# A change to a kernel

A Trainium2 kernel in Tile. Each change is traced through the code before it is run; then its result is given, and at the end why.

## The inputs

From the reference program:

~~~python
D_MODEL = 1024
BATCH = 1
SEQ = 256
DEPTH = 2
CHUNK = 64
N_A_LAYERS = DEPTH // 2
N_B_LAYERS = DEPTH - N_A_LAYERS
SSM_EXPAND = 2
D_INNER = SSM_EXPAND * D_MODEL
SSM_HEAD_DIM = 64
SSM_HEADS = D_INNER // SSM_HEAD_DIM
SSM_GROUPS = 8
SSM_HEADS_PER_GROUP = SSM_HEADS // SSM_GROUPS
D_STATE = 128
D_CONV = 4
CONV_DIM = D_INNER + 2 * SSM_GROUPS * D_STATE
D_IN_PROJ = 2 * D_INNER + 2 * SSM_GROUPS * D_STATE + SSM_HEADS
DT_MIN = 1e-3
DT_MAX = 1e-1
SB_HEADS = 16
SB_HEAD_DIM = D_MODEL // SB_HEADS
SB_WIDTH = SB_HEADS * SB_HEAD_DIM
Q_BLOCK = 128
D_FF = 4 * D_MODEL
DEEPNORM_ALPHA = (2 * DEPTH) ** 0.25
DEEPNORM_BETA = (8 * DEPTH) ** -0.25
LN_EPS = 1e-5
RMS_EPS = 1e-5
DEPTH_2 = 1
H_A = 8
HD_A = 64
W_A = H_A * HD_A
MOBA_BLOCK = 256
MOBA_TOPK = 3
Q_CHUNK = 64
NUM_BUCKETS = 32
MAX_EXACT = NUM_BUCKETS // 2
MAX_DISTANCE = 128
H_B = 4
HD_B = 128
W_B = H_B * HD_B
CONV_K = 4
DN_CHUNK = 64
N_GROUPS = 4
EXPERTS_PER_GROUP = 8
TOPK_IN_GROUP = 2
D_FF_EXPERT = 256
def setup_inputs(seed=0):
    out = dict(first_inputs(seed))
    for name, value in second_inputs(seed + 1).items():
        if name != "x":
            out[name + "_2"] = value
    return out
def setup_inputs(seed=0):
    import zlib
    import numpy as np
    out = dict(_drawn_inputs(seed))
    spreads = {}
    factors = {'ssm_conv_b': 3.473,
     'rel_bias_2': 3.225,
     'final_norm_w_2': 7.716,
     'norm1_w_2': 8.0,
     'norm2_w_2': 5.204,
     'b_mod_2': 3.135,
     'onorm_w_2': 8.0,
     'b_rg_2': 8.0,
     'b_re_2': 45.626}
    for name, (base, spread) in spreads.items():
        noise = np.random.default_rng([zlib.crc32(name.encode()), seed]).standard_normal(out[name].shape)
        drawn = base * np.exp(spread * noise) if base else spread * noise
        out[name] = jnp.asarray(drawn.astype(out[name].dtype))
    for name, factor in factors.items():
        out[name] = (out[name] * factor).astype(out[name].dtype)
    return out
~~~

## The kernel

This version passes the check below. Parts that the changes do not touch are left out, as marked.

~~~python
import math
from contextlib import ExitStack
import numpy as np
import concourse.bass as bass
import concourse.tile as tile
from concourse import mybir
from concourse._compat import with_exitstack
F32 = mybir.dt.float32
F32R = mybir.dt.float32r
I32 = mybir.dt.int32
AF = mybir.ActivationFunctionType
OP = mybir.AluOpType
AX = mybir.AxisListType
PSUM = bass.MemoryType.PSUM
T = 256
D = 1024
# ... lines 17 to 21 left out
def _pv_layout():
    o = 0
    for name, n in (("cw", 128), ("cb", 32), ("dsk", 16), ("nw", 16), ("dtb", 32), ("alog", 32),
                    ("cw2", 48), ("dtb2", 4), ("alog2", 4), ("onw", 1), ("ln", 64), ("n12", 16),
# ... lines 26 to 30 left out
SLOTS = ["hTl", "hTh"] + [f"e{i}" for i in range(6)] + ["raw"] * 4 + ["e6", "raw", "qk", "vT", "moe", "moe2"]
# ... lines 32 to 43 left out
def lay(i):
# ... lines 45 to 50 left out
    def kblocks(w):
        return np.ascontiguousarray(w.reshape(2, 4, 128, 512).transpose(0, 2, 1, 3).reshape(2, 128, 2048))
# ... lines 53 to 61 left out
    for g in range(8):
        bc = np.concatenate([w[:, 4096 + 128 * g:4096 + 128 * g + 128],
                             w[:, 5120 + 128 * g:5120 + 128 * g + 128]], axis=1)
        blocks.append(fcols(bc, 0))
        blocks.append(fcols(w, 2048 + 256 * g))
        blocks.append(fcols(w, 256 * g))
# ... lines 68 to 83 left out
    put("onw", f(i["onorm_w_2"])[0][:, None])
# ... lines 85 to 100 left out
    for l in range(2):
        w1 = f(i["mlp_w1"])[l]
        a[f"w1_{l}"] = np.concatenate([kblocks(w1[:, :512]), fblocks(w1, range(512, 4096, 256))])
# ... lines 104 to 108 left out
    a["w_sv"] = tblocks(f(i["sb_w_v"]))
    a["w_so"] = tblocks(f(i["sb_w_o"])[0])
    a["w_mod"] = np.ascontiguousarray(
        f(i["w_mod_2"])[0].T.reshape(24, 2, 128, 1024).transpose(0, 2, 1, 3).reshape(24, 128, 2048))
    a["onehot"] = _bucket_onehot()
    j = np.arange(128)
    lvl = np.stack([((j[:, None] // (2 * b) == j[None, :] // (2 * b)) & (j[:, None] % (2 * b) < b)
                     & (j[None, :] % (2 * b) >= b)) for b in (1, 2, 4, 8, 16, 32, 64)], axis=1)
    a["lvl"] = np.ascontiguousarray(lvl.astype(np.float32))
# ... lines 118 to 127 stand in the diff
        w = f(i["w_up_" + n + "_2"])[0]
        a["w_up" + n] = np.ascontiguousarray(np.stack([fcols(w, c, 512) for c in (0, 512)]))
    a["w_bo"] = tblocks(f(i["w_out_2"])[0])
    wg = f(i["w_e_gate_2"])[0].reshape(32, 8, 128, 256)
    wu = f(i["w_e_up_2"])[0].reshape(32, 8, 128, 256)
    gu = np.concatenate([wg, wu], axis=3)
    a["w_gu"] = np.ascontiguousarray(gu.reshape(32, 2, 4, 128, 512).transpose(0, 1, 3, 2, 4).reshape(32, 2, 128, 2048))
    a["w_dn"] = np.ascontiguousarray(
        f(i["w_e_down_2"])[0].reshape(32, 2, 128, 1024).transpose(0, 2, 1, 3).reshape(32, 128, 2048))
    return a
def build(tc, A, out, dbg=None):
    nc = tc.nc
    V, S, G, PE = nc.vector, nc.scalar, nc.gpsimd, nc.tensor
    ctx = ExitStack()
    with ctx:
        consts = ctx.enter_context(tc.tile_pool(name="consts", bufs=1))
        raw = ctx.enter_context(tc.tile_pool(name="raw", bufs=5))
        acts = ctx.enter_context(tc.tile_pool(name="acts", bufs=1))
# ... lines 146 to 157 left out
        def wsp_pool(bufs, side="left"):
            return tc.tile_pool(name="wsp", bufs=bufs, side=side, reuse_waits="tile")
        def wload(src):
            r = raw.tile([128, 2048], F32, name="wraw", tag="wraw")
# ... lines 162 to 165 left out
        def split(r, n=2, pool=(), behind=0, pw=0):
# ... lines 167 to 172 left out
            for u in range(n):
                us = slice(u * 1024, u * 1024 + 1024)
                h = wsp_box[-1].tile([128, 1024], F32R, name="whi", tag="whi")
                l = wsp_box[-1].tile([128, 1024], F32R, name="wlo", tag="wlo")
                his.append(S.activation(h, r[:, us], AF.Copy).ins)
                (G if u in pool else V).tensor_tensor(l, r[:, us], h, op=OP.subtract)
                out.append((h, l))
            es.close()
            return out
        def wsplit(src, pool=(), behind=0, pw=0):
            return split(wload(src), pool=pool, behind=behind, pw=pw)
# ... lines 184 to 189 left out
        def quad(pool):
            a = [pdbl(pool, "acc") for _ in range(2)]
# ... lines 192 to 196 left out
        def mm3(o, ah, al, bh, bl, start, stop):
            mm(o, ah, bh, start, False)
            mm(o, ah, bl, False, False)
            return mm(o, al, bh, False, stop)
        def fm(o, hl, xh, xl, f, k=8):
            n = 8 // k
            wh, wl = (x.rearrange("p (f k m) -> p f k m", k=k, m=128)[:, f % n] for x in hl[f // n])
            for c in range(k):
                mm3(o, wh[:, c], wl[:, c], xh[:, c, :], xl[:, c, :], c == 0, c == k - 1)
        def tm(accs, hl, ah, al, k0, first, last, mt=(0, 1), nt=(0, 1)):
# ... lines 207 to 209 left out
            for m in mt:
                ms = slice(m * 128, m * 128 + 128)
                for j, n in order:
                    wh, wl = hl[j]
                    ns = slice(n * 512, n * 512 + 512)
                    st, en = first and j == 0, last and j == 1
                    o = accs[2 * m + n]
                    mm(o, ah[:, k0 + j, ms], wh[:, ns], st, False)
                    mm(o, ah[:, k0 + j, ms], wl[:, ns], False, False)
                    ins = mm(o, al[:, k0 + j, ms], wh[:, ns], False, en)
            return ins
        def softplus(dst, u, e, s_, q):
            S.activation(e, u, AF.Abs)
            S.activation(e, e, AF.Exp, scale=-1.0)
# ... lines 224 to 244 left out
        def sums(work, bank, n, da, ncs, rs):
            p = bank("cs")
            mm(p[:, 0:n], ic, da[:, 0:n], True, True)
            mm(p[:, n:2 * n], iu, da[:, n:2 * n], True, True)
            mm(p[:, 2 * n:3 * n], ic, da[:, n:2 * n], True, True)
            mm(p[:, 3 * n:4 * n], su, da[:, 0:n], True, True)
            cs = p[:, 0:3 * n].rearrange("p (b n) -> p b n", b=3)
            csr = work.tile([128, 3, n], F32, name="csr", tag="th")
            V.tensor_copy(csr, cs)
            V.tensor_scalar(ncs, cs[:, 0:3:2], -1.0, None, op0=OP.mult)
            V.tensor_copy(rs, p[:, 3 * n:4 * n])
            p = bank("csT")
            for b in range(3):
                PE.transpose(p[:n, b * 128:b * 128 + 128], csr[:, b], ident)
            row = work.tile([n, 384], F32, name="csrow", tag="cbm", bufs=2 if n == 32 else 1)
            V.tensor_copy(row, p[:n, 0:384])
            nc.scalar.dma_start(csd[n], row)
        def spread(work, n, h0, nh, bufs):
            t = work.tile([128, nh, 384], F32, name="bc", tag="bc", bufs=bufs)
            src = csd[n]
            nc.scalar.dma_start(t, bass.AP(tensor=src.tensor, offset=src.offset + h0 * 384,
                                           ap=[[0, 128], [384, nh], [1, 384]]))
            for o in (0, 256):
                G.affine_select(out=t[:, :, o:o + 128], in_=t[:, :, o:o + 128], compare_op=OP.is_ge, fill=-1e30,
                                base=0, pattern=[[0, nh], [1, 128]], channel_multiplier=-1)
            return t
        def decayed(t, h, ncs, rs, hh):
            S.activation(t[:, h, 0:128], t[:, h, 0:128], AF.Exp, bias=ncs[:, 0, hh:hh + 1])
            S.activation(t[:, h, 128:256], t[:, h, 128:256], AF.Exp, bias=rs[:, hh:hh + 1])
            S.activation(t[:, h, 256:384], t[:, h, 256:384], AF.Exp, bias=ncs[:, 1, hh:hh + 1])
        def silu2(work, src, dst):
            th = work.tile([128, T], F32, name="th", tag="th")
            S.activation(th, src, AF.Tanh, scale=0.5)
            V.scalar_tensor_tensor(dst, th, 1.0, src, op0=OP.add, op1=OP.mult)
        def conv(work, pp, cw, cb, dst):
            S.activation(dst, pp, AF.Identity, scale=cw[:, 3:4], bias=cb)
# ... lines 281 to 284 left out
            silu2(work, dst, dst)
# ... lines 286 to 304 left out
        V.tensor_scalar(ic, iu, iu[:, 63:64], None, op0=OP.subtract)
        h_t = acts.tile([128, 2, D], F32, name="h", tag="h")
        def phase_mamba():
            with tc.tile_pool(name="mamba", bufs=2, reuse_waits="tile") as work:
                with tc.tile_pool(name="psm", bufs=4, space=PSUM, reuse_waits="tile") as psm:
                    yh, yl = mamba(work, psm)
                    acc = [pst("acc") for _ in range(4)]
                    for b in range(6):
                        tm(acc, wsplit(A["w_ao"][b]), yh, yl, 2 * b, b == 0, False)
                    return finish_ln(acc, [(wsplit(A["w_ao"][b]), yh, yl, 2 * b) for b in (6, 7)], 0)
        def mamba(work, psm):
            def pacc(name):
                return psm.tile([128, 512], F32, name=name, tag="pa")
# ... lines 318 to 321 left out
            wdt = work.tile([128, 8, 32], F32, name="wdt", tag="th")
            hl0 = [tuple(wsp_box[-1].tile([128, 1024], F32R, name=t, tag=t) for t in ("whi", "wlo")) for _ in range(2)]
            tail = None
            for c in range(0, 8, 2):
                cs, ws = slice(c, c + 2), slice(256 * c % 1024, 256 * c % 1024 + 512)
                with ExitStack() as es:
                    if tail:
                        es.enter_context(tc.issue_after(tail))
                    x0 = nc.sync.dma_start(xT[:, cs], A["xT"][:, cs]).ins
                    with tc.issue_after(x0):
                        tail = nc.sync.dma_start(raw0[:, 256 * c:256 * c + 512], A["w_a"][0][:, 256 * c:256 * c + 512]).ins
                S.activation(xh[:, cs], xT[:, cs], AF.Copy)
                V.tensor_tensor(xl[:, cs], xT[:, cs], xh[:, cs], op=OP.subtract)
                h, l = hl0[c // 4]
                S.activation(h[:, ws], raw0[:, 256 * c:256 * c + 512], AF.Copy)
                V.tensor_tensor(l[:, ws], raw0[:, 256 * c:256 * c + 512], h[:, ws], op=OP.subtract)
            with tc.issue_after(tail):
                nc.sync.dma_start(pv, A["pv"])
                nc.sync.dma_start(wdt, A["w_dt"])
# ... lines 341 to 344 left out
            def dt_chain():
# ... lines 346 to 353 left out
                rest.append(decays(work, pacc, 32, u.rearrange("p b n -> p (b n)"), P("alog", 0, 32), dt, ncs, rs))
# ... lines 355 to 359 left out
            def proj(g):
                hl = hl0 if g == 0 else wsplit(A["w_a"][3 * g], (1,))
                hx = g == 0 and wsplit(A["w_a"][1], (0,1))
                B[g] = work.tile([128, T], F32, name="Bg", tag="Bg")
                C[g] = work.tile([128, T], F32, name="Cg", tag="Cg")
                for j, (dst, ch) in enumerate(((B[g], 16 + g), (C[g], 24 + g))):
                    p = pst("pj")
                    fm(p[:, :T], hl, xh, xl, j)
                    conv(work, p[:, :T], P("cw", 4 * ch, 4), P("cb", ch), dst)
                    yield
                hl = hx or wsplit(A["w_a"][3 * g + 1])
                X[g] = work.tile([128, 2, T], F32, name="Xg", tag="Xg")
                for j in range(2):
                    p = pst("pj")
                    fm(p[:, :T], hl, xh, xl, j)
                    conv(work, p[:, :T], P("cw", 4 * (2 * g + j), 4), P("cb", 2 * g + j), X[g][:, j])
                    yield
                hl = wsplit(A["w_a"][3 * g + 2], (1,) if g else (0, 1))
                Z[g] = work.tile([128, 2, T], F32, name="Zg", tag="Zg")
                for j in range(2):
                    p = pst("pj")
                    fm(p[:, :T], hl, xh, xl, j)
                    silu2(work, p[:, :T], Z[g][:, j])
                    yield
            def ssd(g):
# ... lines 385 to 397 left out
                yield
                W = [bcs.pop((g, j)) for j in range(2)]
                for j in range(2):
# ... lines 401 to 403 left out
                    yield
# ... lines 405 to 407 left out
                yield
# ... lines 409 to 423 left out
                yield
# ... lines 425 to 430 left out
                yield
# ... lines 432 to 436 left out
                S.activation(yh[:, 2 * g:2 * g + 2], yz, AF.Copy)
                V.tensor_tensor(yl[:, 2 * g:2 * g + 2], yz, yh[:, 2 * g:2 * g + 2], op=OP.subtract)
            rest = []
            for k, _ in enumerate(proj(0)):
# ... lines 441 to 444 left out
            with tc.issue_after(his[-1]):
                nc.scalar.dma_start(h_t, A["x"].rearrange("(m p) d -> p m d", p=128))
# ... lines 447 to 457 left out
            for _ in range(3):
# ... lines 459 to 467 left out
            return (acts.tile([128, 8, T], F32R, name="hTh", tag="hTh"),
                    acts.tile([128, 8, T], F32R, name="hTl", tag="hTl"))
        def rows_T(hT, m, n):
# ... lines 471 to 476 left out
            return S.activation(hi, p3, AF.Copy), V.tensor_tensor(lo, p3, hi, op=OP.subtract)
        def ln_half(acc, m, n, res):
            r, s6 = res
            ns = slice(512 * n, 512 * n + 512)
# ... lines 481 to 485 left out
        def ln_tile(acc, g, b, hT, m, idx, mid=None, res=None):
            mv = lnp_box[-1].tile([128, 8], F32, name="mv", tag="mv")
            hs = [slice(0, 512), slice(512, 1024)]
            after = None
            stats = []
            if res is None:
                res = ln_res()
                stats.append(ln_half(acc, m, 0, res))
            stats.append(ln_half(acc, m, 1, res))
# ... lines 495 to 503 left out
            for n in range(2):
                V.scalar_tensor_tensor(r[:, hs[n]], r[:, hs[n]], mv[:, 0:1], g[:, hs[n]],
                                       op0=OP.subtract, op1=OP.mult)
# ... lines 507 to 514 left out
        def turn_rest(hT, after=None):
# ... lines 516 to 521 left out
        def finish_ln(acc, units, idx, make_T=True, post=None):
            with tc.issue_after(his[-5]):
                g, b = brow(A["lnr"][idx], "lg"), brow(A["lnr"][idx + 1], "lb")
            hT = new_hT() if make_T else None
            def tms(m, nt):
                for i_, (hl, ah, al, k0, *mt) in enumerate(units):
                    if not mt or m in mt[0]:
                        out = tm(acc, hl, ah, al, k0, False, i_ == len(units) - 1, (m,), nt)
# ... lines 530 to 549 left out
        def phase_mlp(hT, l):
            with tc.tile_pool(name="mlp", bufs=2, reuse_waits="tile") as work, psd_pool() as psd:
# ... lines 552 to 560 left out
                def up(j):
                    hl = wsplit(A[f"w1_{l}"][j], behind=2 * (j == 2))
                    p = pst("u")
                    for f in range(2):
                        fm(p[:, f * T:f * T + T], hl, hT[0], hT[1], f)
# ... lines 566 to 569 left out
                    S.activation(a_h[j], r2, AF.Copy)
                    V.tensor_tensor(a_l[j], r2, a_h[j], op=OP.subtract)
                    return mark
                hl01 = wsplit(A[f"w1_{l}"][0]) + wsplit(A[f"w1_{l}"][1])
                for j in range(2):
                    new_a(j)
                def utm(m):
                    ms = slice(m * 128, m * 128 + 128)
                    p = pst("u")
                    for k in range(8):
                        wh, wl = (x[:, k % 2 * 512:k % 2 * 512 + 512] for x in hl01[k // 2])
                        last = mm3(p, hT[0][:, k, ms], hT[1][:, k, ms], wh, wl, k == 0, k == 7)
# ... lines 582 to 584 left out
                def turn(m, r):
                    ms = slice(m * 128, m * 128 + 128)
# ... lines 587 to 589 left out
                    for j in range(2):
                        pj = p[:, j * T:j * T + T].rearrange("p (c n) -> p c n", c=2)
                        S.activation(a_h[j][:, :, ms], pj, AF.Copy)
                        V.tensor_tensor(a_l[j][:, :, ms], pj, a_h[j][:, :, ms], op=OP.subtract)
# ... lines 594 to 598 left out
                for j in range(16 - nt):
# ... lines 600 to 602 left out
                    tm(acc, wsplit(A[f"w2_{l}"][j], behind=2 * (j == 0)), a_h[j], a_l[j], 0, j == 0, False)
# ... lines 604 to 613 left out
                units = [(wsplit(A[f"w2_{l}"][j]), a_h[j], a_l[j], 0) for j in range(16 - nt, 16)]
# ... lines 615 to 622 left out
        def mod_fill(work, l):
            crow = brow(A["c"], "crow", work)
            th = work.tile([128, D], F32, name="cth", tag="cth", bufs=1)
            def fill(j):
                if j >= 12:
                    return
                if j == 0:
                    S.activation(th, crow, AF.Tanh, scale=0.5)
                    V.scalar_tensor_tensor(crow, th, 1.0, crow, op0=OP.add, op1=OP.mult)
                    V.tensor_scalar(crow, crow, 0.5, None, op0=OP.mult)
                b = 12 * l + j
                r = wload(A["w_mod"][b])
                for u in range(2):
                    V.scalar_tensor_tensor(th, r[:, u * 1024:u * 1024 + 1024], 1.0, crow, op0=OP.mult, op1=OP.mult,
                                           accum_out=modc[:, 2 * b + u:2 * b + u + 1])
            return fill
        def distance_rows(work):
            oh = work.tile([33, 384], F32, name="oh", tag="boh", bufs=1)
            nc.scalar.dma_start(oh, A["onehot"])
            relx = work.tile([33, 8], F32, name="relx", tag="brx", bufs=1)
            V.memset(relx, -1e30)
            nc.scalar.dma_start(relx[0:32], A["rel"])
            def rows():
# ... lines 646 to 648 left out
                S.activation(bb, p[:8, :384], AF.Copy)
# ... lines 650 to 657 left out
        def stick(work, psd, hT):
# ... lines 659 to 675 left out
            hls = [wsplit(A["w_sv"][b]) for b in range(3)]
            for m in range(2):
                for b in range(3):
                    last = tm(acc, hls[b], hT[0], hT[1], 2 * b, b == 0, False, mt=(m,))
                if m == 0:
                    turn_rest(hT, last)
            tm(acc, wsplit(A["w_sv"][3]), hT[0], hT[1], 6, False, True)
            for m in range(2):
                for n in range(2):
                    S.activation(v[:, m, n * 512:n * 512 + 512], acc[2 * m + n], AF.Copy)
            def proj(b):
                for dst, src, sc in ((qT, "w_sq", 0.125), (kT, "w_sk", 1.0)):
                    hl = wsplit(A[src][b])
                    p = pst("qk")
                    for f in range(2):
                        fm(p[:, f * T:f * T + T], hl, hT[0], hT[1], f)
                        yield
                    S.activation(dst[:, 2 * b:2 * b + 2], p.rearrange("p (c n) -> p c n", c=2), AF.Copy, scale=sc)
            zt, wt = {}, {}
            def score(c):
                z = zt[c] = pdbl(psd, "z")
                for h in range(2):
                    hs = slice(h * 64, h * 64 + 64)
                    mm(z[:, h, 0:256], kT[hs, c, 0:128], qT[hs, c, :], True, False)
                for h in range(2):
                    hs = slice(h * 64, h * 64 + 64)
# ... lines 702 to 706 left out
                S.activation(e, e, AF.Exp, scale=-1.0)
                S.activation(e, e, AF.Ln, bias=1.0)
# ... lines 709 to 723 left out
            def value(c):
# ... lines 725 to 731 left out
                S.activation(oh[:, c], p[:, :T], AF.Copy)
                V.tensor_tensor(ol[:, c], p[:, :T], oh[:, c], op=OP.subtract)
            for b in range(5):
# ... lines 735 to 747 left out
                if b == 4:
                    acc = [pst("acc") for _ in range(2)] + [None] * 2
                    hls = [wsplit(A["w_so"][i]) for i in range(3)]
                    for i in range(3):
                        tm(acc, hls[i], oh, ol, 2 * i, i == 0, False, mt=(0,))
# ... lines 753 to 760 left out
            for i in range(2):
                tm(acc, hls[i], oh, ol, 2 * i, i == 0, False, mt=(1,))
            return finish_ln(acc, [(hls[2], oh, ol, 4, (1,)), (wsplit(A["w_so"][3]), oh, ol, 6, (0, 1))], 4)
# ... lines 764 to 767 left out
        def phase_mod():
# ... lines 769 to 774 left out
            row = lnp_box[-1].tile([48, 128], F32, name="mrow", tag="mrow", bufs=1)
            V.tensor_copy(row, p[:48, :128])
            nc.scalar.dma_start(modr_, row)
        def rms_r(pool, src, n):
            q = pool.tile([128, 8], F32, name="rq", tag="mv")
            for j in range(2):
                js = slice(512 * j, 512 * j + 512)
# ... lines 782 to 786 left out
        def rms_tile(pool, hT, k, m, n):
# ... lines 788 to 790 left out
            ms = slice(m * 128, m * 128 + 128)
            gc, bc = modg[:, 8 * k:8 * k + 8], modc[:, 24 * k:24 * k + 8]
            for q in range(2):
# ... lines 794 to 798 left out
                hi, lo = (x[:, 4 * q:4 * q + 4, ms] for x in hT)
                for c in range(4):
                    j = 4 * q + c
                    pc = p[:, c * 128:c * 128 + 128]
                    if q == 0:
                        V.tensor_scalar(v[:, c], pc, gc[:, j:j + 1], bc[:, j:j + 1], op0=OP.mult, op1=OP.add)
                    else:
                        S.activation(v[:, c], pc, AF.Identity, scale=gc[:, j:j + 1], bias=bc[:, j:j + 1])
                if q == 0:
                    V.tensor_copy(hi, v)
                else:
                    S.activation(hi, v, AF.Copy)
                lo = (V if q + m else G).tensor_tensor(lo, v, hi, op=OP.subtract).ins
            return lo
        def phase_mixer(keep, hT):
            gates = [keep.tile([128, 8, T], F32, name="gates", tag=t) for t in ("gA", "gB")]
            with wsp_pool(4, "right") as w_:
                wsp_box.append(w_)
                with tc.tile_pool(name="mixw", bufs=1, reuse_waits="tile") as work, \
                        tc.tile_pool(name="psm", bufs=4, space=PSUM, reuse_waits="tile") as psm:
                    mhl = branches(keep, work, psm, hT, gates)
                raw2 = ctx.enter_context(tc.tile_pool(name="raw2", bufs=1, reuse_waits="tile"))
                small = ctx.enter_context(tc.tile_pool(name="small", bufs=1, reuse_waits="tile"))
                with tc.tile_pool(name="mixo", bufs=2, reuse_waits="tile") as work, \
                        tc.tile_pool(name="pso", bufs=4, space=PSUM, reuse_waits="tile") as psd:
                    rt = mixer_out(keep, small, work, psd, *mhl[:2])
                    rt.early = mhl[2]
                    return raw2, rt
        def branches(keep, work, psm, hT, gates):
            def pa(name):
                return psm.tile([128, 512], F32, name=name, tag="pa")
            def v4(p):
# ... lines 831 to 850 stand in the diff
            nc.scalar.dma_start(bias, bass.AP(tensor=bd.tensor, offset=bd.offset + 127,
                                              ap=[[8 * 384 - 1, 128], [384, 8], [1, 256]]))
            ncs = work.tile([128, 2, 4], F32, name="ncs2", tag="ncs2")
            rs = work.tile([128, 4], F32, name="rs2", tag="rs2")
# ... lines 855 to 863 stand in the diff
                    mm(p[:16, :T], w16[:, c], hT[0][:, c], c == 0, False)
                    mm(p[:8, :T], w16[:, c, 0:8], hT[1][:, c], False, c == 7)
                baT = work.tile([16, T], F32, name="baT", tag="v_", bufs=2)
                V.tensor_copy(baT, p[:16, :T])
                p = pa("baT")
                for b in range(2):
                    PE.transpose(p[:, b * 16:b * 16 + 16], baT[:, b * 128:b * 128 + 128], ident[:16, :16])
                p4 = p[:, :32].rearrange("p (b a n) -> p b a n", b=2, a=2)
                ba = work.tile([128, 2, 8], F32, name="ba", tag="ba")
                V.tensor_copy(ba, p4[:, :, 0])
                V.tensor_tensor(ba, p4[:, :, 1], ba, op=OP.add)
                S.activation(beta, ba[:, :, 4:8], AF.Tanh, scale=0.5)
                V.tensor_scalar(beta, beta, 0.5, 0.5, op0=OP.mult, op1=OP.add)
                u = work.tile([128, 2, 4], F32, name="u", tag="u")
                dt = work.tile([128, 8], F32, name="dt", tag="dt")
                V.tensor_tensor(u, ba[:, :, 0:4], P("dtb2", 0, 4).unsqueeze(1).to_broadcast([128, 2, 4]), op=OP.add)
                return decays(work, pa, 4, u.rearrange("p b n -> p (b n)"), P("alog2", 0, 4), dt, ncs, rs)
# ... lines 881 to 887 stand in the diff
            plan = [("w_bqkv", 2), ("w_bqa", 0), ("w_bqkv", 3), ("w_bqa", 1), ("w_bqkv", 0), ("w_bka", 0),
                    ("w_bqkv", 1), ("w_bka", 1), ("w_bqkv", 4)]
            def proj2(name, b):
                ns = [(name, b)]
                if (name, b) in plan[:-1]:
                    ns.append(plan[plan.index((name, b)) + 1])
                for x in ns:
                    if x not in ahead:
                        ahead[x] = wsplit(A[x[0]][x[1]], (1,))
                hl = ahead.pop((name, b))
                for f in range(2):
                    p = pst("pj")
                    fm(p[:, :T], hl, hT[0], hT[1], f)
                    yield p[:, :T]
            def qkv(b):
                for f, p in enumerate(proj2("w_bqkv", b)):
                    c = 2 * b + f
                    if c < 8:
                        conv(work, p, P("cw2", 4 * c, 4), 0.0, QK[:, c])
# ... lines 907 to 909 left out
                    vs.append((c - 8, v_))
            vs = []
            def vturn():
                c, v_ = vs.pop(0)
                p = pa("vtp")
                for k in range(2):
                    PE.transpose(p[:, k * 128:k * 128 + 128], v_[:, k * 128:k * 128 + 128], ident)
                S.activation(vt[:, :, c], p[:, :T].rearrange("p (b n) -> p b n", b=2), AF.Copy, scale=0.5)
            def qka(dst, src, b, scale):
                for f, p in enumerate(proj2(src, b)):
                    S.activation(dst[:, 2 * b + f], p, AF.Copy, scale=scale)
            rq = work.tile([128, 2, 8], F32, name="rq2", tag="rq2")
            pq = pa("ssq")
            def squares(c):
                sq = work.tile([128, 2, T], F32, name="sq", tag=f"X{(c // 2) % 2}")
                S.activation(sq, QK[:, c:c + 2], AF.Square)
# ... lines 926 to 933 left out
            def normed(c):
                p = pa("rqb")
# ... lines 936 to 939 left out
                V.tensor_tensor(QK[:, c:c + 2], QK[:, c:c + 2], p.rearrange("p (c n) -> p c n", c=2), op=OP.mult)
            MT = work.tile([128, 4, 384], F32, name="MT", tag="MT")
            PT = work.tile([128, 4, 384], F32, name="PT", tag="PT")
            def kkqk(h):
                decayed(dec, h, ncs, rs, h)
                k_ = QK[:, 4 + h]
                for rhs, dst in ((k_, MT), (QK[:, h], PT)):
                    p = pa("kk")
# ... lines 948 to 954 left out
            def masked(lv, d):
                t = work.tile([128, 4, 128], F32, name="ml", tag=f"ml{d}")
                G.tensor_tensor(t, MT[:, :, 256 * d:256 * d + 128], lm[:, lv].unsqueeze(1).to_broadcast([128, 4, 128]),
# ... lines 958 to 961 left out
            def level0(d, m0):
                p = pa("t0")
                for h in range(4):
                    PE.transpose(v4(p)[:, h], m0[:, h], ident)
                V.tensor_tensor(Tn[d], idb, v4(p), op=OP.subtract)
            Xs = {}
            def level_x(lv, d):
                ml = masked(lv, d)
                p = pa("X")
                for h in range(4):
                    mm(v4(p)[:, h], ml[:, h], Tn[d][:, h], True, True)
                X = Xs[d] = work.tile([128, 4, 128], F32, name="X", tag=f"X{d}")
                S.activation(X, v4(p), AF.Copy)
            def level_t(lv, d):
                X = Xs[d]
                if lv < 6:
                    p2 = pa("Y")
                    for h in range(4):
                        mm(v4(p2)[:, h], Tt[d][:, h], X[:, h], True, True)
                    V.tensor_tensor(Tn[d], Tn[d], v4(p2), op=OP.subtract)
                p3 = pa("Z")
                for h in range(4):
                    mm(v4(p3)[:, h], X[:, h], Tt[d][:, h], True, True)
                V.tensor_tensor(Tt[d], Tt[d], v4(p3), op=OP.subtract)
            ya = []
            def attend(c):
                PT = []
                pss = [pst("s"), pst("s")]
                for h in range(2):
                    hs = slice(h * 64, h * 64 + 64)
                    mm(pss[h][:, 0:128], qa[hs, c, 0:128], ka[hs, c, 0:128], True, True)
                for h in range(2):
                    hs = slice(h * 64, h * 64 + 64)
                    mm(pss[h][:, 128:384], qa[hs, c, 128:256], ka[hs, c, :], True, True)
                ss_ = []
                for h in range(2):
# ... lines 998 to 1000 left out
                    V.tensor_tensor(s[:, 0:128], p[:, 0:128], bias[:, hh, 128:256], op=OP.add)
                    V.tensor_tensor(s[:, 128:384], p[:, 128:384], bias[:, hh], op=OP.add)
# ... lines 1003 to 1005 left out
                    S.activation(s[:, 0:128], s[:, 0:128], AF.Exp, bias=mx[:, 0:1], accum_out=mx[:, 2:3])
                    S.activation(s[:, 128:384], s[:, 128:384], AF.Exp, bias=mx[:, 1:2], accum_out=mx[:, 3:4])
# ... lines 1008 to 1010 left out
                    ss_.append(s)
                yield
                for h in range(2):
                    p = pst("pt")
                    for b in range(3):
                        PE.transpose(p[:, b * 128:b * 128 + 128], ss_[h][:, b * 128:b * 128 + 128], ident)
                    pt = work.tile([128, 384], F32, name="pt", tag="pt", bufs=4)
                    S.activation(pt, p[:, :384], AF.Copy)
                    PT.append(pt)
                yield
                p = pst("o")
                for h in range(2):
                    mm(p[h * 64:h * 64 + 64, 0:256], va[:, 0, (2 * c + h) * 64:(2 * c + h) * 64 + 64],
                       PT[h][:, 0:256], True, False)
                for h in range(2):
                    mm(p[h * 64:h * 64 + 64, 128:256], va[:, 1, (2 * c + h) * 64:(2 * c + h) * 64 + 64],
                       PT[h][:, 256:384], False, True)
                if not ya:
                    ya.append(work.tile([128, 2, 4, T], F32R, name="ya", tag="QK"))
                S.activation(ya[0][:, 0, c], p[:, :T], AF.Copy)
                V.tensor_tensor(ya[0][:, 1, c], p[:, :T], ya[0][:, 0, c], op=OP.subtract)
                yield
# ... lines 1033 to 1042 stand in the diff
                        yield
                for h in range(2):
                    early.append(acts.tile([128, 2048], F32, name="eraw", tag=SLOTS[h]))
                    nc.sync.dma_start(early[h], A["w_gu"][16 * h, 0])
                for half in range(2):
                    ha = wsplit(A["w_upa"][half])
                    for f in range(4):
                        c = 4 * half + f
                        p = pst("up")
                        fm(p[:, :T], ha, ya[0][:, 0], ya[0][:, 1], f, k=4)
                        if not c:
                            ma.append(work.tile([128, 8, T], F32, name="ma", tag="bias"))
                        V.scalar_tensor_tensor(ma[0][:, c], gates[0][:, c], 1.0, p[:, :T], op0=OP.add, op1=OP.mult)
                        yield
            fl = fillers()
            def fill(n=1):
                for _ in range(n):
                    next(fl, 0)
            def attention():
                for c in range(4):
                    yield from attend(c)
# ... lines 1064 to 1098 left out
            for d in range(2):
                V.tensor_tensor(Tt[d], idb, m0[d], op=OP.subtract)
# ... lines 1101 to 1113 left out
            p = pa("w0")
            for h in range(4):
                mm(v4(p)[:, h], Tt[0][:, h], vt[:, 0, h], True, True)
            w.append(work.tile([128, 4, 128], F32, name="w0", tag="Tn0"))
            S.activation(w[0], v4(p), AF.Copy)
            ss = work.tile([128, 2, 8], F32, name="ss", tag="ss")
            po = []
            def values(b):
                po.append(pa(f"o{b}"))
                for h in range(4):
                    o = v4(po[b])[:, h]
                    if b == 0:
                        mm(o, PT[:, h, 0:128], w[0][:, h], True, True)
                    else:
                        mm(o, PT[:, h, 128:256], w[0][:, h], True, False)
                        mm(o, PT[:, h, 256:384], w[1][:, h], False, True)
                for h in range(4):
                    junk = work.tile([128, 128], F32, name="junk", tag="jk", bufs=2)
                    S.activation(junk, v4(po[b])[:, h], AF.Square, accum_out=ss[:, 0, 4 * b + h:4 * b + h + 1])
                r = slice(4 * b, 4 * b + 4)
                V.tensor_scalar(ss[:, 1, r], ss[:, 0, r], 1.0 / 128, 1e-6, op0=OP.mult, op1=OP.add)
                G.tensor_tensor(ss[:, 1, r], ss[:, 1, r], nhalf[:, r], op=OP.pow)
            fill()
            p = pa("R")
            for h in range(4):
                mm(v4(p)[:, h], MT[:, h, 128:256], w[0][:, h], True, True)
            V.tensor_tensor(vt[:, 1], vt[:, 1], v4(p), op=OP.subtract)
            values(0)
            fill(2)
            p = pa("w1")
            for h in range(4):
                mm(v4(p)[:, h], Tt[1][:, h], vt[:, 1, h], True, True)
            w.append(work.tile([128, 4, 128], F32, name="w1", tag="Tn1"))
            S.activation(w[1], v4(p), AF.Copy)
            fill(2)
            values(1)
# ... lines 1150 to 1167 stand in the diff
            for half in range(2):
                hb = wsplit(A["w_upb"][half])
                for f in range(4):
                    c = 4 * half + f
                    p = pst("up")
                    fm(p[:, :T], hb, yb[0], yb[1], f, k=4)
                    t = work.tile([128, T], F32, name="mt", tag="v_", bufs=2)
                    V.scalar_tensor_tensor(t, gates[1][:, c], 1.0, p[:, :T], op0=OP.add, op1=OP.mult)
                    V.tensor_tensor(t, t, ma[0][:, c], op=OP.add)
                    S.activation(mh[:, c], t, AF.Copy)
                    V.tensor_tensor(ml[:, c], t, mh[:, c], op=OP.subtract)
            return mh, ml, early
        def mixer_out(keep, small, work, psd, mh, ml):
            g1 = brow(modr[2], "g1", work, nc.sync)
            acc = [psd.tile([128, 512], F32, name="acc", tag="acc") for _ in range(4)]
            for b in range(2):
                tm(acc, wsplit(A["w_bo"][b]), mh, ml, 2 * b, b == 0, False)
            wu = [u for b in (2, 3) for u in wsplit(A["w_bo"][b])]
# ... lines 1186 to 1197 left out
            def wo(m, n, us):
                ms, ns = slice(m * 128, m * 128 + 128), slice(n * 512, n * 512 + 512)
                o = acc[2 * m + n]
                for u in us:
                    wh, wl = wu[u]
                    mm(o, mh[:, 4 + u, ms], wh[:, ns], False, False)
                    mm(o, mh[:, 4 + u, ms], wl[:, ns], False, False)
                    mm(o, ml[:, 4 + u, ms], wh[:, ns], False, u == 3)
# ... lines 1206 to 1209 left out
            def add(m, n, t=None):
                ns = slice(n * 512, n * 512 + 512)
# ... lines 1212 to 1214 left out
            def turn(m, n, junk):
# ... lines 1216 to 1221 left out
                S.activation(junk, h_t[:, m, n * 512:n * 512 + 512], AF.Square, scale=D ** -0.5,
                             accum_out=q[:, m, n:n + 1])
                if n == 0:
                    S.activation(x, p3, AF.Copy)
                    return
                S.activation(x[:, 0:2], p3[:, 0:2], AF.Copy)
# ... lines 1228 to 1254 left out
            def last(pool):
                junk = pool.tile([128, 512], F32, name="junk", tag="oc", bufs=1)
                turn(1, 1, junk)
# ... lines 1258 to 1263 left out
        class Router:
# ... lines 1265 to 1306 left out
            def weigh(self, m):
                c, t0, t1 = self.sc[:, m], self.top[:, m, 0], self.top[:, m, 1]
                S.activation(c[:, 3:4], t0[:, 0:1], AF.Copy, scale=-1.0)
                S.activation(self.ge[:, m], self.lg[:, m, 0:4], AF.Exp, bias=c[:, 3:4], accum_out=c[:, 4:5])
                V.reciprocal(c[:, 5:6], c[:, 4:5])
                V.tensor_tensor(c[:, 6:7], t1[:, 1:2], t1[:, 0:1], op=OP.subtract)
# ... lines 1313 to 1320 left out
            def split(self, m, pool, tag):
                h = self.hs[m]
                for n in range(2):
                    ns = slice(n * 512, n * 512 + 512)
                    t = pool.tile([128, 512], F32, name="hr", tag=tag)
                    S.activation(t, h_t[:, m, ns], AF.Copy, scale=self.r[m])
                    S.activation(h[:, 0, ns], t, AF.Copy)
                    G.tensor_tensor(h[:, 1, ns], t, h[:, 0, ns], op=OP.subtract)
# ... lines 1329 to 1347 left out
            def masks(self, k):
# ... lines 1349 to 1352 left out
                V.tensor_tensor(self.msk, g[:, 0:16], g[:, 16:32], op=OP.subtract)
# ... lines 1354 to 1362 left out
        def moe(keep, work, psy, raw2, rt):
            nb, first = [0], []
            def eload(src=None):
                k = SLOTS[nb[0] % len(SLOTS)]
                nb[0] += 1
                if rt.early:
                    first.append(rt.early.pop(0))
                    return first[-1]
                if len(SLOTS) < nb[0] <= len(SLOTS) + 6 and src is not None:
                    r = first[nb[0] - len(SLOTS) - 1]
                    for hf in (slice(0, 1024), slice(1024, 2048)):
# ... lines 1374 to 1384 left out
                if len(first) < len(SLOTS):
                    first.append(r)
# ... lines 1387 to 1403 left out
            yacc = [pst("yacc") for _ in range(4)]
# ... lines 1405 to 1411 left out
        def final(exp, work, yacc):
# ... lines 1413 to 1415 left out
            n0, n1 = slice(0, 512), slice(512, 1024)
            def square(m, n, ns):
                f = work.tile([128, 512], F32, name="xf", tag="eyh")
                return S.activation(f, x[:, m, ns], AF.Square, scale=D ** -0.5, accum_out=q[:, m, n:n + 1]).ins
            def out_row(m):
                S.activation(x[:, m, n0], x[:, m, n0], AF.Copy, scale=q[:, m, 3:4])
# ... lines 1422 to 1439 left out
        class Experts:
# ... lines 1441 to 1450 left out
                return self.psy.tile([128, 512], F32, name=name, tag="py")
# ... lines 1452 to 1474 left out
            def drain(self, q, p, d2, act):
                for j in range(2):
                    d = 2 * d2 + j
                    gc, bc = modg[:, 8 + d:9 + d], modc[:, 24 + d:25 + d]
                    pj = p[:, j * 256:j * 256 + 256]
                    if act[j]:
                        S.activation(self.xgs[q][:, d], pj, AF.Identity, scale=gc, bias=bc)
                    else:
                        V.tensor_scalar(self.xgs[q][:, d], pj, gc, bc, op0=OP.mult, op1=OP.add)
# ... lines 1484 to 1491 left out
            def prep(self, q):
                if q not in self.xgs:
# ... lines 1494 to 1497 left out
                    for d2 in range(4):
# ... lines 1499 to 1502 left out
                        yield
# ... lines 1504 to 1515 left out
            def gu(self, i):
                wt = [[None] * 2 for _ in range(2)]
                for h in range(2):
                    for e in range(2):
                        wt[e][h] = self.eload(A["w_gu"][16 * e + i, h]).rearrange("p (k n) -> p k n", k=4)
# ... lines 1521 to 1526 left out
                S.activation(a, p[:, :256], AF.Tanh, scale=0.5)
                V.scalar_tensor_tensor(a, a, 1.0, p[:, :256], op0=OP.add, op1=OP.mult)
                V.scalar_tensor_tensor(a, a, self.rt.msk[:, i:i + 1], p[:, 256:], op0=OP.mult, op1=OP.mult)
            def dload(self, i):
                src = [A["w_dn"][16 * e + i] for e in range(2)]
                if i < 15:
                    return [self.eload(s_).rearrange("p (f n) -> p f n", f=2) for s_ in src]
                wd = [self.eload().rearrange("p (f n) -> p f n", f=2) for _ in range(2)]
                for n in range(2):
                    ns = slice(n * 512, n * 512 + 512)
# ... lines 1537 to 1539 left out
            def turn(self, i):
# ... lines 1541 to 1545 left out
                S.activation(self.aTs[i], p[:, :256].rearrange("p (f n) -> p f n", f=2), AF.Copy)
            def down(self, k):
# ... lines 1548 to 1550 left out
                for n in range(2):
# ... lines 1552 to 1557 left out
                    th, tl = (("ohs", "oc"), ("ohs", "oT"))[n] if k == 7 else ("eyh", "eyl")
                    yh = self.work.tile([128, 512], F32R, name="yh", tag=th)
                    yl = self.work.tile([128, 512], F32R, name="yl", tag=tl, bufs=1 if tl == "oc" else 2)
                    S.activation(yh, py, AF.Copy, scale=cw)
                    V.scalar_tensor_tensor(yl, py, cw, yh, op0=OP.mult, op1=OP.subtract)
                    ys.append((yh, yl))
# ... lines 1564 to 1572 left out
            def run(self, rnd, yacc):
# ... lines 1574 to 1582 left out
                with tc.manual_schedule(engines={PE.engine}):
                    if rnd:
                        for _ in self.prep(0):
                            pass
                    for k in range(8):
# ... lines 1588 to 1590 left out
                        if k + rnd == 0:
                            for _ in self.prep(0):
# ... lines 1593 to 1616 left out
            def grows(self):
                self.rows = self.keep.tile([128, 2, D], F32, name="rows", tag="gA")
                for k, cols, scale in ((0, modc[:, 40:48], 0.5), (1, P("fin", 0, 8), 1.0)):
                    for n in range(2):
# ... lines 1621 to 1624 left out
                        S.activation(self.rows[:, k, n * 512:n * 512 + 512], p, AF.Copy, scale=scale)
# ... lines 1626 to 1641 left out
        with lnp_pool() as lnp_, wsp_pool(8) as wp_:
            lnp_box.append(lnp_)
            wsp_box.append(wp_)
# ... lines 1645 to 1668 left out
~~~

## The check

Each version is built for the chip and then run in the instruction-level simulator with its race detector on. The run must end, and the outputs must be finite and agree with the reference within bounds. A version can fail by a data race, a semaphore race, a deadlock, NaN or inf, wrong values, a read of memory that it has not written, or a refusal by the build. The simulator fills memory that was never written with NaN and refuses most reads of bytes that still belong to an earlier tile. Tile gives a tile its slot at its first write; tiles of one tag take their slots in the order in which the code first writes them, while other ready work may be reordered; a deadlock over slots is found when the kernel is built.

## Change 1, to the kernel above

~~~diff
--- before.py
+++ after.py
@@ -118,10 +118,11 @@
     a["rel"] = f(i["rel_bias_2"])
     w = f(i["w_in_2"])[0]
     cols = {n: range(c, c + k, 256) for n, c, k in (("qa", 0, 512), ("ka", 512, 512), ("qkv", 1536, 1536),
-                                                    ("z", 3072, 512), ("g", 3592, 2048))}
+                                                    ("g", 3592, 2048))}
     for n, c in cols.items():
         a["w_b" + n] = fblocks(w, c)
     a["w_bva"] = kblocks(w[:, 1024:1536])
+    a["w_bz"] = kblocks(w[:, 3072:3584])
     ba = np.concatenate([w[:, 3588:3592], w[:, 3584:3588]], axis=1)
     a["w_bba"] = np.ascontiguousarray(ba.reshape(8, 128, 8).transpose(1, 0, 2))
     for n in "ab":
@@ -831,20 +832,36 @@
                 return p.rearrange("p (h n) -> p h n", h=4)
             for tag, n, bufs in (("va", 1024, 1), ("pt", 384, 4), ("s", 384, 3), ("lm", 896, 1), ("cbm", 384, 1), ("bc", 1536, 1), ("ml0", 512, 1),
                                  ("ml1", 512, 1), ("MT", 1536, 1), ("PT", 1536, 1), ("Tn0", 512, 1), ("Tn1", 512, 1),
-                                 ("X0", 512, 1), ("X1", 512, 1), ("zz", 1024, 1), ("bias", 2048, 1), ("QK", 2048, 1)):
+                                 ("X0", 512, 1), ("X1", 512, 1), ("zz", 1024, 1), ("thz", 512, 1), ("bias", 2048, 1), ("QK", 2048, 1)):
                 work.tile([128, n], F32, name=tag, tag=tag, bufs=bufs)
+            wba = work.tile([128, 8, 8], F32, name="wba", tag="wba")
+            nc.sync.dma_start(wba, A["w_bba"])
+            w16 = work.tile([128, 8, 16], F32R, name="w16", tag="w16")
             va = work.tile([128, 2, 512], F32, name="va", tag="va")
-            vacc = [pa("va") for _ in range(2)]
-            hls = [wsplit(A["w_bva"][b], pool=(0, 1)) for b in range(2)]
-            for m in range(2):
+            zz = work.tile([128, 2, 512], F32, name="zz", tag="zz")
+            def rows_in(p, hls, m):
                 ms = slice(m * 128, m * 128 + 128)
                 for c in range(8):
                     hl = hls[c // 4]
                     wh, wl = (x[:, (c % 2) * 512:(c % 2) * 512 + 512] for x in hl[c % 4 // 2])
-                    mm3(vacc[m], hT[0][:, c, ms], hT[1][:, c, ms], wh, wl, c == 0, c == 7)
-                S.activation(va[:, m], vacc[m], AF.Copy)
-            wba = work.tile([128, 8, 8], F32, name="wba", tag="wba")
-            nc.scalar.dma_start(wba, A["w_bba"])
+                    mm3(p, hT[0][:, c, ms], hT[1][:, c, ms], wh, wl, c == 0, c == 7)
+            def silu_rows(p, m):
+                th = work.tile([128, 512], F32, name="thz", tag="thz")
+                S.activation(th, p, AF.Tanh, scale=0.5)
+                V.scalar_tensor_tensor(zz[:, m], th, 1.0, p, op0=OP.add, op1=OP.mult)
+            hva = [wsplit(A["w_bva"][b], pool=(0, 1)) for b in range(2)]
+            pva, pz = ([pa(n) for _ in range(2)] for n in ("va", "z"))
+            rows_in(pva[0], hva, 0)
+            S.activation(va[:, 0], pva[0], AF.Copy)
+            hz = [wsplit(A["w_bz"][b], pool=(0, 1)) for b in range(2)]
+            rows_in(pz[0], hz, 0)
+            silu_rows(pz[0], 0)
+            S.activation(w16[:, :, 0:8], wba, AF.Copy)
+            V.tensor_tensor(w16[:, :, 8:16], wba, w16[:, :, 0:8], op=OP.subtract)
+            rows_in(pva[1], hva, 1)
+            S.activation(va[:, 1], pva[1], AF.Copy)
+            rows_in(pz[1], hz, 1)
+            silu_rows(pz[1], 1)
             lm = work.tile([128, 7, 128], F32, name="lm", tag="lm")
             nc.scalar.dma_start(lm, A["lvl"])
             bias = work.tile([128, 8, 256], F32, name="bias", tag="bias")
@@ -855,9 +872,6 @@
             beta = work.tile([128, 2, 4], F32, name="beta", tag="beta")
             onw = work.tile([128, 1], F32, name="onw", tag="onw")
             V.tensor_scalar(onw, P("onw"), 0.5, None, op0=OP.mult)
-            w16 = work.tile([128, 8, 16], F32R, name="w16", tag="w16")
-            S.activation(w16[:, :, 0:8], wba, AF.Copy)
-            V.tensor_tensor(w16[:, :, 8:16], wba, w16[:, :, 0:8], op=OP.subtract)
             def dt_chain():
                 p = pst("ba")
                 for c in range(8):
@@ -881,7 +895,6 @@
             QK = work.tile([128, 8, T], F32, name="QK", tag="QK")
             vT = keep.tile([128, 2, 2, 4, 128], F32, name="vT", tag="vT")
             vt = vT[:, 0]
-            zz = work.tile([128, 4, T], F32, name="zz", tag="zz")
             qk = keep.tile([128, 2, 4, T], F32, name="qk", tag="qk")
             qa, ka = qk[:, 0], qk[:, 1]
             ahead = {}
@@ -1033,10 +1046,6 @@
             ma = []
             early = []
             def fillers():
-                for b in range(2):
-                    for f, p in enumerate(proj2("w_bz", b)):
-                        silu2(work, p, zz[:, 2 * b + f])
-                        yield
                 for b in range(8):
                     for f, p in enumerate(proj2("w_bg", b)):
                         S.activation(gates[b // 4][:, 2 * b % 8 + f], p, AF.Tanh, scale=0.5)
@@ -1150,18 +1159,18 @@
             fill(2)
             yb2 = keep.tile([128, 2, 4, T], F32R, name="yb", tag="vT")
             yb = [yb2[:, d] for d in range(2)]
-            ybt = zz
             for b in range(2):
                 os_ = work.tile([128, 4, 128], F32, name="os_", tag=f"X{b}")
                 V.tensor_tensor(os_, v4(po[b]), ss[:, 1, 4 * b:4 * b + 4].unsqueeze(2).to_broadcast([128, 4, 128]),
                                 op=OP.mult)
+                V.tensor_tensor(os_, os_, zz[:, b].rearrange("p (h n) -> p h n", h=4), op=OP.mult)
                 p = pa("ot")
                 for h in range(4):
                     PE.transpose(v4(p)[:, h], os_[:, h], ident)
                 bs = slice(b * 128, b * 128 + 128)
-                V.scalar_tensor_tensor(ybt[:, :, bs], v4(p), onw[:, 0:1], zz[:, :, bs], op0=OP.mult, op1=OP.mult)
-                S.activation(yb[0][:, :, bs], ybt[:, :, bs], AF.Copy)
-                V.tensor_tensor(yb[1][:, :, bs], ybt[:, :, bs], yb[0][:, :, bs], op=OP.subtract)
+                S.activation(yb[0][:, :, bs], v4(p), AF.Copy, scale=onw[:, 0:1])
+                V.scalar_tensor_tensor(yb[1][:, :, bs], v4(p), onw[:, 0:1], yb[0][:, :, bs],
+                                       op0=OP.mult, op1=OP.subtract)
             fill(40)
             mh = keep.tile([128, 8, T], F32R, name="mh", tag="gA")
             ml = keep.tile([128, 8, T], F32R, name="ml", tag="qk")
~~~

### Trace

1. The hunks in order.
   - (a) `lay`: "z" leaves `cols`; `w_bz` becomes `kblocks(w[:, 3072:3584])`.
   - (b) `branches` head: new tag `thz`; `wba`, `w16` and `zz` are created earlier; `wba` is loaded on `nc.sync`; `rows_in` and `silu_rows` are added. Weights `hva`, `hz` use tags `whi`/`wlo`, and PSUM tiles `pva`, `pz` use tag `pa`.
   - (c) The old `w16` build is removed.
   - (d) The old `zz` tile is removed.
   - (e) The `w_bz` loop leaves `fillers` (four yields).
   - (f) The output gate is applied before the transpose, and `onw` moves into the copies that produce `yb`.

2. Hunk (a): do the shapes and contents agree? `kblocks` takes a 1024 x 512 matrix, reshapes it to (2,4,128,512), transposes it and returns (2,128,2048). Columns 3072 to 3583 are 512 wide, so it fits. `wload` reads [128,2048], and `A["w_bz"][b]` has b = 0 and 1. Within block b, `split` gives u = 0 and 1, each [128,1024], covering k-chunks 4b+2u and 4b+2u+1. In `rows_in`, c = 0 uses hls[0], pair 0, columns 0:512. c = 3 uses hls[0], pair 1, columns 512:1024. c = 7 uses hls[1], pair 1, columns 512:1024. These are the right k-chunks. The old reader `proj2("w_bz", b)` is removed with (e), and the printed `plan` does not name `w_bz`, so no printed line reads the old layout.

3. Hunk (b), operands. `S.activation(th, p, AF.Tanh, scale=0.5)` reads PSUM on ScalarE. `V.scalar_tensor_tensor(zz[:, m], th, 1.0, p, ...)` has one SBUF and one PSUM input, and the Trainium skill allows VectorE at most one PSUM tensor input. Output `zz[:, m]` is [128,512] and so is p. `wba` is written by the DMA before `S.activation(w16[:, :, 0:8], wba, AF.Copy)`. These operands are legal.

4. Hunk (b), weight slots: how many `whi` tiles live at once? `phase_mixer` opens `wsp_pool(4, "right")` and does `wsp_box.append(w_)` before calling `branches`, so `wsp_box[-1]` in `split` is a pool with four slots per tag. One `wsplit` with n=2 writes two `whi` and two `wlo`.
   - `hva = [wsplit(A["w_bva"][b], ...) for b in range(2)]` writes whi#0 to whi#3, filling all four slots.
   - `hz = [wsplit(A["w_bz"][b], ...) for b in range(2)]` writes whi#4 to whi#7, needing four more.
   
   The replaced code held only two `wsplit` results at a time, exactly four slots. The new code wants eight tiles, with `hva` still to be read after `hz` is written.

5. When is whi#0 released? Its accessors are the split, the c = 0,1 matmuls of `rows_in(pva[0], hva, 0)` and the c = 0,1 matmuls of `rows_in(pva[1], hva, 1)`. The last of these stands after `rows_in(pz[0], hz, 0)` in the code. The release follows all accessors, so the write of whi#4, `S.activation(h, r[:, us], AF.Copy)` for `A["w_bz"][0]`, needs the `pva[1]` matmuls to be finished.

6. Can the scheduler escape by pulling `rows_in(pva[1], hva, 1)` ahead of `rows_in(pz[0], hz, 0)`? The former's inputs, `hva` and `hT`, do not depend on `hz`. Without another constraint, this ready work could move forward on the PE. The constraint to test is PSUM: `pva, pz = ([pa(n) for _ in range(2)] for n in ("va", "z"))` draws all four from `psm`, tag `pa`, bufs=4. Slots are given at the first write, and tiles of one tag are first written in the code's order. That order is:
   - `pva[0]` by `rows_in(pva[0], hva, 0)`;
   - `pz[0]` by `rows_in(pz[0], hz, 0)`;
   - `pva[1]` by `rows_in(pva[1], hva, 1)`;
   - `pz[1]` last.
   
   Creating the tiles earlier, in the order va, va, z, z, does not change this, since the `pa()` call gives no slot. Having four PSUM slots does not change it either, because the order of first writes stands.

7. The chain by hand:
   - The first matmul into `pz[0]`, c = 0, reads whi#4.
   - whi#4 needs a slot, and all four hold whi#0 to whi#3.
   - whi#0 is released only after the c = 0,1 matmuls of `rows_in(pva[1], hva, 1)`.
   - The first of those is the first write of `pva[1]`, which comes after the first write of `pz[0]`.
   - That first write of `pz[0]` is the matmul the chain started from.
   
   The cycle is closed. `wlo`'s four slots are full too. With `reuse_waits="tile"` the waits on a slot may be finer, but whi#0 still has an unissued reader.

8. Could an unseen line enlarge the pool? The lines between `wsp_box.append(w_)` and the call are printed and add nothing to `wsp_box`. The body of `wsp_pool` passes `bufs` straight to `tc.tile_pool`. Lines 167 to 172 of `split` are left out, but the printed allocations name `wsp_box[-1]` with no `bufs` argument, so four holds.

9. Remaining hunks. (c) and (d): `w16` is written before `dt_chain`, and `zz` is written before its new reader. (e): four fewer yields move later filler work forward against `fill(n)`; `ya[0]` must exist before the `w_upa` loop, and the lines driving `attention()` are left out, so this stays open.

10. Hunk (f): is the value the same? Previously the product was transposed(os_) x onw x zz with zz channel-major. Now zz[:, b] holds 128 tokens by 512 channels, viewed as 4 heads x 128, matching `os_`. After the transpose the partitions are the 128 channels of a head, which suits the per-partition `onw`. The factor 0.5 in `onw` still cancels the doubled SiLU. yb[1] = v4(p)*onw - yb[0] is the low part. It has one PSUM input and one SBUF tensor, with `onw` a pointer scalar. The values agree.

11. Space: `thz` adds 2 KiB per partition to `mixw`; `zz` keeps 4 KiB. The total cannot be formed from the printed lines.

12. Weighing: the slot cycle of steps 4 to 7 follows from printed lines and holds on every schedule, so it is met when the kernel is built. The filler shift and the space growth are only possibilities. The forecast is a deadlock over the `whi`/`wlo` slots found by the build.

Verdict before the run: it deadlocks (chance of passing: 8 in 100).

### Result

The version deadlocked.

~~~text
DeadlockException: Deadlock detected!
Tile whi_7461 (needed by I-7463, InstActivation from kernel.py::178) is waiting for a slot of tag 'whi' (without tag= or offset=, a tile's tag is its name) of pool 'wsp' (bufs=4); all of that tag's slots are held by whi_7412, whi_7416, whi_7422, whi_7426.
Tile wraw_7782 (needed by I-7783, InstDMACopy from kernel.py::163) is waiting for a slot of tag 'wraw' (without tag= or offset=, a tile's tag is its name) of pool 'raw' (bufs=5); all of that tag's slots are held by wraw_7459, wraw_7469, wraw_7636, wraw_7646, wraw_7720.
Tile eraw_9420 (needed by I-9421, InstDMACopy from kernel.py::1055) is waiting for a slot of tag 'hTh' of pool 'acts' (bufs=1); all of that tag's slots are held by hTh_7197.
Tile eraw_9418 (needed by I-9419, InstDMACopy from kernel.py::1055) is waiting for a slot of tag 'hTl' of pool 'acts' (bufs=1); all of that tag's slots are held by hTl_7198.
If the tiles on a line above must be live at the same time, raise bufs= for their tag or give some of them another tag.
  line 1674, in kernel: with _tile.TileContext(nc) as tc:
~~~

## Trying a fix

Steps 4 to 7 found this fault. In the message `whi_7461` is the first high half of `hz`. The four holders, `whi_7412`, `whi_7416`, `whi_7422` and `whi_7426`, are `hva`'s and fill `bufs=4`. The other lines follow from that stall. `hva`'s last reader must precede `hz`.

~~~diff
--- before.py
+++ after.py
@@ -854,4 +854,6 @@
             rows_in(pva[0], hva, 0)
             S.activation(va[:, 0], pva[0], AF.Copy)
+            rows_in(pva[1], hva, 1)
+            S.activation(va[:, 1], pva[1], AF.Copy)
             hz = [wsplit(A["w_bz"][b], pool=(0, 1)) for b in range(2)]
             rows_in(pz[0], hz, 0)
@@ -859,6 +861,4 @@
             S.activation(w16[:, :, 0:8], wba, AF.Copy)
             V.tensor_tensor(w16[:, :, 8:16], wba, w16[:, :, 0:8], op=OP.subtract)
-            rows_in(pva[1], hva, 1)
-            S.activation(va[:, 1], pva[1], AF.Copy)
             rows_in(pz[1], hz, 1)
             silu_rows(pz[1], 1)
~~~

`pva[1]` is now first written before `pz[0]`, so all readers of `hva` can finish before `hz` takes the four slots per tag. `hz` alone needs four, and `pa` still has four tiles. The build traced the whole body, so `ya[0]` existed where the shortened fillers read it. An open risk is a second slot cycle behind left-out fill counts, for instance between `ma` and `bias`. A pass is likelier than not. Chance of passing: 80 in 100.

The patched version passed the check.

The run confirms the reordering, with `thz` and the shortened `fillers` in place; it was not run on a chip. The patch cures the fault for the check. It gives up the change's interleaving: `hz` no longer feeds matmuls between the two `hva` passes. The first try's "`hva`'s last reader must precede `hz`" is too strong, since eight slots per tag would also break the cycle, if they fit.

## Why change 1 failed

The rule that decides comes from the check's text: a tile gets its slot at its first write, and tiles of one tag are first written in code order. The message shows only the full tag, not the PSUM order that closes the cycle. Before the change, the four high and four low tiles of `w_bva`, then named `hls`, fitted the four slots of each tag, and no later `wsplit` stood before their last readers.

On a chip. The build stops while the instructions are being ordered, so no program exists and nothing reaches a chip.

The trace in hindsight. The forecast was right, by the right cause. For `whi`, steps 4 to 7 decided it and hold. The message confirms step 8's four slots, although part of `split` was left out. Step 6's PSUM link is from the rule, not the message. The doubts of steps 9 and 11 are settled for the check: the patched version keeps the shortened `fillers` and `thz`, and passes.

To carry over. When a change interleaves the readers of two weight sets, count the split tiles live at the first read of the second set against the pool's bufs. Then check whether the first set's last readers can run earlier, given the order of first writes within their PSUM tag.
